# A change to a kernel

A Trainium2 kernel in Tile. Each change is traced through the code before it is run; then its result is given, and at the end why.

## The inputs

From the reference program:

~~~python
D_MODEL = 1024
BATCH = 1
SEQ = 1024
DEPTH = 1
DEC_BATCH = 8
DEC_SEQ = 1
PAST_LEN = 8192
PAGE_SIZE = 128
RMS_EPS = 1e-6
SC_DIM = D_MODEL
SC_WIDTH = 3
SSM_D_INNER = 2 * D_MODEL
SSM_HEAD_DIM = 64
SSM_HEADS = SSM_D_INNER // SSM_HEAD_DIM
SSM_STATE = 128
SSM_GROUPS = 4
SSM_CONV = 4
SSM_CHUNK = 128
SSM_CONV_DIM = SSM_D_INNER + 2 * SSM_GROUPS * SSM_STATE
MEM_LEN = 256
ATTN_HEADS = 4
ATTN_HEAD_DIM = D_MODEL // ATTN_HEADS
ATTN_DIM = ATTN_HEADS * ATTN_HEAD_DIM
N_BRANCHES = 3
FFN_HIDDEN = ((8 * D_MODEL // 3 + 255) // 256) * 256
IN_SIZES = (SC_DIM, SC_DIM, SC_DIM, SSM_D_INNER, SSM_CONV_DIM, SSM_HEADS, ATTN_DIM, N_BRANCHES * D_MODEL)
IN_COLS = sum(IN_SIZES)
kernel_name = 'hybrid_gated_conv_ssd_memattn_step'
~~~

The reference program's inputs, by name, type and shape:

~~~text
x_prompt: float32 [1, 1024, 1024]
x_sample: float32 [8, 1, 1024]
mem_prompt: float32 [1, 256, 1024]
cache_mem_k: float32 [1, 8, 256, 4, 256]
cache_mem_v: float32 [1, 8, 256, 4, 256]
state_conv: float32 [1, 8, 2, 1024]
state_ssm_conv: float32 [1, 8, 3, 3072]
state_ssm: float32 [1, 8, 32, 64, 128]
norm_mix_w: float32 [1, 1024]
w_in: float32 [1, 1024, 12320]
sc_conv_w: float32 [1, 3, 1024]
w_sc_out: float32 [1, 1024, 1024]
ssm_conv_w: float32 [1, 4, 3072]
ssm_conv_b: float32 [1, 3072]
ssm_dt_bias: float32 [1, 32]
ssm_a_log: float32 [1, 32]
ssm_d: float32 [1, 32]
ssm_norm_w: float32 [1, 2048]
w_ssm_out: float32 [1, 2048, 1024]
norm_mem_w: float32 [1, 1024]
w_mem_k: float32 [1, 1024, 1024]
w_mem_v: float32 [1, 1024, 1024]
w_attn_o: float32 [1, 1024, 1024]
w_merge_o: float32 [1, 1024, 1024]
norm_ffn_w: float32 [1, 1024]
w_ffn_gate: float32 [1, 1024, 2816]
w_ffn_up: float32 [1, 1024, 2816]
w_ffn_down: float32 [1, 2816, 1024]
norm_final_w: float32 [1024]
~~~

## The kernel

This version passes the check below. Parts that the changes do not touch are left out, as marked.

~~~python
from collections import deque
from contextlib import ExitStack, nullcontext
import concourse.bass as bass
import concourse.tile as tile
from concourse import mybir
from concourse.masks import make_identity
from concourse._compat import with_exitstack
F32 = mybir.dt.float32
F32R = mybir.dt.float32r
AF = mybir.ActivationFunctionType
ALU = mybir.AluOpType
AX = mybir.AxisListType
PSUM = bass.MemoryType.PSUM
DRAM = bass.MemoryType.DRAM
P = 128
D = 1024
T = 1024
NS = 8
TT = T + NS
NCH = 3
CW = TT // NCH
HT = TT // 2
HC = HT // 2
# ... lines 24 to 30 left out
NCK = T // P
MEM = 256
AH = 4
FH = 2816
NF = FH // P
C_SCB, C_SCC, C_SCX, C_Z, C_XBC, C_DT, C_Q, C_G = 0, 1024, 2048, 3072, 5120, 8192, 8224, 9248
@with_exitstack
def tile_kernel(ctx: ExitStack, tc, a, o):
    nc = tc.nc
    V, S, G, PE, SY = nc.vector, nc.scalar, nc.gpsimd, nc.tensor, nc.sync
    def f32(t):
        return t.bitcast(F32)
# ... lines 43 to 48 stand in the diff
    dp = ctx.enter_context(tc.tile_pool(name="scratch", bufs=1, space=DRAM))
    psm = ctx.enter_context(tc.tile_pool(name="psm", bufs=2, space=PSUM))
    mm_stack = ExitStack()
    pmm = [None]
    def mm_ps(name):
        return pmm[0].tile([P, NCH, 512], F32, tag="mm", name=name)
    def sm_ps(name):
        return psm.tile([P, 512], F32, tag="sm", name=name)
    def dram(name, shape):
        return dp.tile(shape, F32, tag=name, name=name)
    def act_tile(part, name, dt=F32R, shape=(P, TT)):
        return ap_.tile(list(shape), dt, tag=part, name=name)
    THIRDS = ((252, 0, 260), (512, 260, 772), (1024, 772, TT))
    def flat(ps):
        return ps.rearrange("p n c -> p (n c)")[:, 252 : 252 + TT]
    def thirds(ps, x):
        f = ps.rearrange("p n c -> p (n c)")
        for at, lo, hi in THIRDS:
            yield f[:, at : at + hi - lo], x[:, lo:hi]
    ident = cp.tile([P, P], F32, tag="ident", name="ident")
# ... lines 69 to 75 stand in the diff
    )
    root = cp.tile([P, 1], F32, tag="root", name="root")
    S.activation(root, ones[:, 0:1], AF.Sqrt)
    prm = cp.tile([P, 208], F32, tag="prm", name="prm")
    PC = {}
    def rsqrt(pool, out, src, n, shape, name):
        v = pool.tile(shape, F32, tag="rs_v" + name, name="rs_v")
        t = pool.tile(shape, F32, tag="rs_t" + name, name="rs_t")
        V.tensor_scalar(v, src, 1.0 / n, EPS, op0=ALU.mult, op1=ALU.add)
        ins = S.activation(t, v, AF.Sqrt)
        V.reciprocal(out, t)
        V.tensor_mul(t, out, out)
        V.scalar_tensor_tensor(t, v, -0.5, t, op0=ALU.mult, op1=ALU.mult)
        V.scalar_tensor_tensor(out, t, 1.5, out, op0=ALU.add, op1=ALU.mult)
        return ins.ins
    def minus_two_roots(v, r, t):
        S.activation(t, v, AF.Ln)
        S.activation(r, t, AF.Exp, scale=-0.5)
        S.activation(t, r, AF.Square)
        V.tensor_mul(t, v, t)
        V.scalar_tensor_tensor(t, t, -3.0, r, op0=ALU.add, op1=ALU.mult)
    prev = {}
    def in_turn(key, ins):
        if key in prev:
            tc.add_manual_dep(
                ins.ins, prev[key].name,
                mybir.DependencyInfo(mybir.DependencyClass.NoSync, mybir.DependencyReason.DATA),
                reason="in_turn",
            )
        prev[key] = ins.ins
    loaded = {}
    def load_raw(src, name):
        raw = wp.tile([P, 1024], F32, tag="raw", name=name + "r")
        if len(src.shape) == 3:
            in_turn("raw", SY.dma_start(raw.rearrange("p (k c) -> p k c", k=src.shape[1]), src))
        else:
            in_turn("raw", SY.dma_start(raw, src))
# ... lines 113 to 124 left out
    def weights(src, name):
# ... lines 126 to 128 left out
        hi = wp.tile([P, 1024], F32R, tag="whi", name=name + "h")
        lo = wp.tile([P, 1024], F32R, tag="wlo", name=name + "l")
        in_turn("hi", S.copy(hi, raw))
        in_turn("lo", V.tensor_sub(lo, raw, f32(hi)))
        return hi, lo
    def ev_tile(name, shape=(P, TT + 4), dt=F32):
        return ev.tile(list(shape), dt, tag="ev", name=name)
    def split_act(src, name):
        hi = act_tile("ah", name + "h")
        lo = act_tile("al", name + "l")
        S.copy(hi, src)
        V.tensor_sub(lo, src, f32(hi))
        return hi, lo
    pend = deque()
    def tick():
        if pend:
            f = pend.popleft()
            if f is not None:
                f()
    def flush():
        while pend:
            tick()
    pace = [3, 0.0]
    seam, owed = [], []
    def gemm(w, acts, name, width=P, off=0):
        hi, lo = w
        ps = mm_ps(name)
# ... lines 156 to 160 left out
        for k, (ah, al) in enumerate(acts):
# ... lines 162 to 164 left out
                owed.pop()()
            for _ in range(marks.count(k)):
                tick()
            ks = slice(k * width + off, k * width + off + P)
            for i, (wt, x) in enumerate(((hi, ah), (hi, al), (lo, ah))):
                for po, xc in thirds(ps, x):
                    PE.matmul(po, wt[:, ks], xc, start=(k == 0 and i == 0), stop=(k == nk - 1 and i == 2))
        return ps
    def wblock(w, col):
        return w[:, col : col + P].rearrange("(k p) c -> p k c", p=P)
    HS = [slice(0, HT), slice(HT, TT)]
# ... lines 176 to 184 stand in the diff
        f = hv(ps)
        for lo, hi in HALF:
            yield f[:, lo:hi], x[:, at + lo : at + hi]
    def st_raw(src, name):
        raw = wp.tile([P, 1024], F32, tag="raw", name=name)
        in_turn("raw", SY.dma_start(raw.rearrange("p (k c) -> p k c", k=KD), src))
        return raw
    def st_split(src, name, n=1024):
        hi = wp.tile([P, 1024], F32R, tag="whi", name=name + "h")
        lo = wp.tile([P, 1024], F32R, tag="wlo", name=name + "l")
        in_turn("hi", S.copy(hi[:, :n], src))
        in_turn("lo", V.tensor_sub(lo[:, :n], src, f32(hi)[:, :n]))
        return hi, lo
    def st_ps(tag, name):
        return pst[0].tile([P, 2, 512], F32, tag=tag, name=name)
    def st_prod(forms, ps, w, off, f, start):
        for kt in range(4):
            xh, xl = forms[f][kt]
            ks = slice(off + kt * P, off + (kt + 1) * P)
            for i, (wt, x) in enumerate(((w[0], xh), (w[0], xl), (w[1], xh))):
                for po, xc in halves_of(ps, x):
                    PE.matmul(
                        po, wt[:, ks], xc, start=(start and kt == 0 and i == 0), stop=(kt == 3 and i == 2),
                        skip_group_check=True,
                    )
    def st_early(blocks, forms):
        for first in range(0, len(blocks), 3):
            held = []
            for i, (src1, nm, out, keep) in enumerate(blocks[first : first + 3]):
                wA = st_split(st_raw(src1, f"{nm}Er"), f"{nm}E")
                ps = st_ps(f"m{i}", f"{nm}e")
                o1 = out()
                st_prod(forms, ps, wA, 0, "B11", True)
                S.copy(o1[:, HS[1]], hv(ps))
                held.append((wA, ps, o1, keep))
            for wA, ps, o1, keep in held:
# ... lines 221 to 236 stand in the diff
        return sb
    def st_sums2(*args):
        return st_split(st_adds2(*args), f"{args[3]}T")
    def st_begin(src1, src2, nm, sums):
        raw1, raw2 = st_raw(src1, f"{nm}r1"), st_raw(src2, f"{nm}r2")
        wA = st_split(raw1, f"{nm}A")
        sa = sums(f"{nm}sa")
        V.tensor_add(sa[:, :512], raw2[:, :512], raw2[:, 512:])
        V.tensor_add(sa[:, 512:], sa[:, :512], raw1[:, :512])
        wS = st_split(sa, f"{nm}S")
        return raw1, raw2, sa, wA, wS
    def strassen(src1, src2, forms, nm, sums, outs, early=None, after_t3=None, ready=None, hook=None, add=False, begun=None, mid=None):
        if begun is not None:
# ... lines 250 to 256 stand in the diff
            st_prod(forms, ps, w, off, f, start)
        def put(o, ps):
            if add:
                V.tensor_tensor(o, hv(ps), o, op=ALU.add)
            else:
                S.copy(o, hv(ps))
        o11, o12, o21, o22 = outs()
        if early is None:
            pc = st_ps(tags[2], f"{nm}{tags[2]}")
            if begun is None:
                wA = st_split(raw1, f"{nm}A")
            prod(pa, wA, 0, "B11", True)
        else:
            tick()
        if ready is not None:
            raw1, raw2, sa, wS, wT = ready
        elif early is not None:
            raw1, raw2, sa, wS = st_sums(src1, src2, nm, sums, freed[0])
        else:
            if begun is None:
                sa = sums(f"{nm}sa")
                V.tensor_add(sa[:, :512], raw2[:, :512], raw2[:, 512:])
                V.tensor_add(sa[:, 512:], sa[:, :512], raw1[:, :512])
                wS = st_split(sa, f"{nm}S")
            put(o11, pa)
        if ready is None:
            sb = st_adds2(raw1, raw2, sa, nm, sums)
# ... lines 284 to 287 left out
        prod(pb, wS, 0, "T1", True)
        put(o22, pb)
        prod(pa, wS, 512, "nT2", early is not None)
        if early is None:
            put(o12, pa)
            prod(pc, wA, 512, "B21", True)
            V.tensor_tensor(o11, hv(pc), o11, op=ALU.add)
        else:
            S.copy(o21, o12)
            V.tensor_sub(o22, o22, o12)
            freed[0] = V.tensor_tensor(o12, hv(pa), o12, op=ALU.add).ins
        if mid is not None:
            mid()
        if ready is None:
            wT = st_split(sb, f"{nm}T")
        tick()
        prod(pa, wT, 0, "T3", False)
        if after_t3 is not None:
            after_t3()
        V.tensor_tensor(o22, o22, hv(pa), op=ALU.subtract)
        prod(pb, wT, 512, "B22", False)
        V.tensor_tensor(o12, o12, hv(pb), op=ALU.subtract)
        tick()
        wD = st_split(raw2[:, 512:], f"{nm}D", 512)
        prod(pa, wD, 0, "T4", False)
        if early is not None:
            V.tensor_tensor(o21, hv(pa), o21, op=ALU.add)
            return o21
        return hv(pa)
    def split_to(hi, lo, src, behind=None):
        S.copy(hi, src)
        with nullcontext() if behind is None else tc.issue_after(behind):
            V.tensor_sub(lo, src, f32(hi))
    xT_d = dram("xT_d", [KD, P, TT])
    sc_d = dram("sc_d", [8, P, TT])
    yb_d = dram("yb_d", [16, P, TT])
    at_d = dram("at_d", [8, P, TT])
    gt_d = dram("gt_d", [24, P, TT])
    mg_d = dram("mg_d", [KD, P, TT])
    yr_d = dram("yr_d", [KD, P, TT])
    yg_d = dram("yg_d", [KD, P, TT])
    xs_d = dram("xs_d", [24, P, TT])
    zs_d = dram("zs_d", [16, P, TT])
    r_d = dram("r_d", [1, TT])
    x2_d = dram("x2_d", [KD, P, TT])
# ... lines 333 to 338 stand in the diff
    ac_d = dram("ac_d", [GROUPS, NCK, HPG, P])
    ea_d = dram("ea_d", [GROUPS, NCK, HPG, P])
# ... lines 341 to 349 stand in the diff
    ch_stack = ExitStack()
    ch = ch_stack.enter_context(tc.tile_pool(name="ch", bufs=1))
    h_sc = ch.tile([P, 8, 16], F32, tag="h_sc", name="h_sc")
    h_xc = ch.tile([P, 24, 24], F32, tag="h_xc", name="h_xc")
    xn = [(act_tile("ah", f"xnh{k}"), act_tile("al", f"xnl{k}")) for k in range(KD)]
    xw = [act_tile(("ah", "al")[k % 2], f"xw{k}", F32) for k in range(KD)]
    with tc.tile_pool(name="p0", bufs=1) as p0, tc.tile_pool(name="pop", bufs=1, space=PSUM) as pop:
        ps_b0, ps_c0 = (
            [pop.tile([P, 512], F32, tag=f"{n}{i}", name=f"ps_{n}{i}") for i in range(3)] for n in ("B", "C")
        )
        xin = []
        def load_x(i):
            t = ev_tile(f"x{i}", (P, D)) if i < 5 else p0.tile([P, D], F32, tag=f"x{i}", name=f"x{i}")
            SY.dma_start(t, a["x_prompt"][0, i * P : (i + 1) * P, :])
            xin.append(t)
        for i in range(2):
            load_x(i)
        for col, name in ((16 * P, "wB0"), (20 * P, "wC0")):
            loaded[name] = load_raw(wblock(w_in, C_XBC + col), name)
        w_dt = load_raw(wblock(w_in, C_DT), "wdt")
        for i in range(2, NCK):
            load_x(i)
        xs_sb = p0.tile([NS, D], F32, tag="xs", name="xs_sb")
# ... lines 373 to 376 left out
        ps = sm_ps("ps_mix")
# ... lines 378 to 381 left out
        at = 0
        for key, src, n in (
            ("mem", a["norm_mem_w"], 8),
            ("ffn", a["norm_ffn_w"], 8),
# ... lines 386 to 389 left out
        ):
# ... lines 391 to 395 left out
            done = 0
# ... lines 397 to 418 left out
        def part(g):
# ... lines 420 to 424 left out
        def to_xn(g, k, ps):
            hi, lo = xn[k]
# ... lines 427 to 473 left out
        def first_weights(ins, cast):
# ... lines 475 to 477 left out
                hi = wp.tile([P, 1024], F32R, tag="whi", name=name + "h")
# ... lines 479 to 481 left out
            for raw, hi in ws:
                lo = wp.tile([P, 1024], F32R, tag="wlo", name="wl")
                with tc.issue_after(ins):
                    in_turn("lo", V.tensor_sub(lo, raw, f32(hi)))
                yield hi, lo
        def first_products(g, k):
            c, n = part(g), parts[g][1]
            ah, al = xn[k]
            ks = slice(k * P, (k + 1) * P)
            for ps, (wh, wl) in ((ps_b0, w_b0), (ps_c0, w_c0)):
                bank, at_c = places[g]
                po = ps[bank][:, at_c : at_c + n]
# ... lines 494 to 537 left out
        for u, ps in zip(firsts, (ps_b0, ps_c0)):
# ... lines 539 to 545 left out
        for u, ps in zip(firsts, (ps_b0, ps_c0)):
# ... lines 547 to 552 left out
        ps = sm_ps(f"ps_h{nr}_{q0}")
# ... lines 554 to 574 left out
        ps = sm_ps("ps_dtT")
# ... lines 576 to 589 left out
        V.tensor_scalar(mx, x0, 0.0, None, op0=ALU.max)
        V.scalar_tensor_tensor(u, x0, -1.0, x0, op0=ALU.mult, op1=ALU.min)
        S.activation(u, u, AF.Exp)
        V.tensor_scalar(z, u, 2.0, None, op0=ALU.add)
# ... lines 594 to 599 left out
        V.scalar_tensor_tensor(q, q, 1.0, z, op0=ALU.add, op1=ALU.mult)
        V.scalar_tensor_tensor(dt_flat, q, 2.0, mx, op0=ALU.mult, op1=ALU.add)
# ... lines 602 to 608 left out
        ps = sm_ps("ps_ac")
# ... lines 610 to 624 left out
        for half in range(2):
# ... lines 626 to 635 left out
    def dt_sample():
# ... lines 637 to 642 left out
        ps = sm_ps("ps_ex")
        for i in range(4):
            exs = pd_.tile([NS, 1024], F32, tag="wide", bufs=2, name=f"exs{i}")
            val = dtT[:NS, 8, :] if i < 2 else esm
            hv = val[:, (i % 2) * 16 : (i % 2) * 16 + 16]
# ... lines 648 to 658 left out
    def conv(acc, u, hist, key, ct, nt, taps, bias):
        w = [par(key, j * nt + ct) for j in range(taps)]
        hv = hist[:, ct, :].rearrange("p (b j) -> p b j", j=taps - 1)
# ... lines 662 to 673 left out
    def sc_pairs(ct):
        accs = []
        for i in (ct, ct + 1):
# ... lines 677 to 681 left out
            pa = strassen(
# ... lines 683 to 694 left out
        pend.extend([steps.popleft() for _ in range(2)])
# ... lines 696 to 698 left out
        pa = strassen(
# ... lines 700 to 726 left out
    def xbc_pair(c1, c2, after_t3=None):
# ... lines 728 to 731 left out
        pa = strassen(
# ... lines 733 to 739 left out
        ps = proj(C_Z + i * P, f"z{i}")
# ... lines 741 to 743 left out
    def plain_pair(col, dst, i, nm, func, hook=None, after_t3=None):
# ... lines 745 to 748 left out
        pa = strassen(
# ... lines 750 to 764 left out
    def sp_tile(shape, tag, name, bufs=2, at="ssd"):
        return pool[at].tile(shape, F32, tag=tag, bufs=bufs, name=name)
    def bc_rows():
        ps = sm_ps("psbc")
# ... lines 769 to 782 left out
        samp[p] = act_tile(("ah", "al")[p % 2], f"st{p}", F32), samp["r"]
# ... lines 784 to 820 left out
        pend.extend([steps.popleft() for _ in range(n)])
        pair()
        assert not pend
    def ssd_pieces(g, xg, bcg, hold):
# ... lines 825 to 874 left out
        def second(c):
# ... lines 876 to 881 left out
            if c > 0:
                po = sm_ps("po" + nm)
# ... lines 884 to 889 left out
            py = sm_ps("py" + nm)
# ... lines 891 to 900 left out
        def third(c):
# ... lines 902 to 908 left out
            else:
                s_new = state["next"]
                ins = V.tensor_tensor(s_new, pss, s_new, op=ALU.add)
# ... lines 912 to 962 left out
        zs = act_tile(("ah", "al")[t % 2], f"zs{g}{t}", F32)
# ... lines 964 to 984 left out
    def group_norm(g, xg, hold):
# ... lines 986 to 1004 left out
        def scale(ts):
# ... lines 1006 to 1013 left out
        for half in range(2):
# ... lines 1015 to 1021 left out
    pfx = pa_stack.enter_context(tc.tile_pool(name="xfx", bufs=3, side="right"))
# ... lines 1023 to 1032 left out
    def fx_tile(part, name, shape):
        return pfx.tile(list(shape), F32R, tag=part, name=name)
# ... lines 1035 to 1039 left out
        for kt in (k0, k0 + 1):
            split_to(*xforms[f][kt], raw(kt))
    def make_forms():
        for k0 in (0, 2):
            for kt in (k0, k0 + 1):
                b11, b12, _, _ = halves(kt)
                V.tensor_sub(b11, b12, b11)
            split_form("T1", k0, fx_tile, lambda kt: halves(kt)[0])
        for k0 in (0, 2):
            for kt in (k0, k0 + 1):
                b11, b12, _, b22 = halves(kt)
                V.tensor_sub(raw3[kt // 2][:, HS[kt % 2]], b22, b12)
                V.tensor_sub(b22, b11, b22)
            split_form("nT2", k0, fx_tile if k0 == 0 else act_tile, lambda kt: halves(kt)[3])
    def make_forms4():
        for k0 in (0, 2):
            for kt in (k0, k0 + 1):
                _, _, b21, b22 = halves(kt)
                V.scalar_tensor_tensor(b21, b22, -1.0, b21, op0=ALU.mult, op1=ALU.subtract)
            split_form("T4", k0, act_tile, lambda kt: halves(kt)[2])
    def again(rb):
        ts = []
        for kt in range(4):
            if kt % 2 == 0:
                ts.append(ev_tile(f"again{kt}"))
            b12 = ts[-1][:, HS[kt % 2]]
# ... lines 1066 to 1087 left out
        ps = sm_ps(f"ps_mt{m}{half}")
# ... lines 1089 to 1092 left out
    def mem_split(m, half, ps):
        hi, lo = memT[m]
# ... lines 1095 to 1104 left out
        for half in range(2):
            mem_split(m, half, pss[half])
    pss_kv = []
    def kv_block(j, q):
# ... lines 1109 to 1115 left out
        for k2 in range(2):
            k = q * 2 + k2
            ks = slice(k2 * 512, (k2 + 1) * 512)
# ... lines 1119 to 1140 left out
        for kt in range(4):
# ... lines 1142 to 1146 left out
    st_stack = ExitStack()
# ... lines 1148 to 1188 left out
    def load_group(g):
        xg, bcg, _ = groups[g]
        for i, part in ((16, "ah"), (20, "al")):
# ... lines 1192 to 1195 left out
            t = act_tile(("ah", "al")[i % 2], f"x{g}{i}", F32)
# ... lines 1197 to 1202 left out
        for kt in range(4):
# ... lines 1204 to 1210 left out
        pool[name] = ssd.enter_context(tc.tile_pool(name=name, bufs=2, side="right"))
# ... lines 1212 to 1236 left out
        nm = f"{i}{m}"
# ... lines 1238 to 1247 left out
        ps = gemm(weights(wblock(w, m * P), f"wo{nm}"), acts, f"po{nm}")
# ... lines 1249 to 1262 left out
    for i, (src, w) in enumerate(ins[:3]):
# ... lines 1264 to 1281 left out
        pend.append(lambda g=g, hold=hold: [z_load(g, t, hold) for t in range(2)])
# ... lines 1283 to 1300 left out
        ps = sm_ps(f"pcs{w}_{q}")
# ... lines 1302 to 1308 left out
        states.append(lambda q=q: conv_state(tail_xc, q, 11, o["p_xconv"][0, 0], o["s_xconv"][0, :, 2, :], 3))
    att_stack = ExitStack()
    at = att_stack.enter_context(tc.tile_pool(name="att", bufs=2))
    if True:
# ... lines 1313 to 1417 left out
        def a_scores(h, l2):
# ... lines 1419 to 1421 left out
            for i in range(2):
                ls = slice((l2 * 2 + i) * P, (l2 * 2 + i + 1) * P)
                po = ps[:, i * MEM : (i + 1) * MEM]
# ... lines 1425 to 1435 left out
                heads[h][1] = [(act_tile("ah", f"pTh{h}{m}"), act_tile("al", f"pTl{h}{m}")) for m in range(2)]
# ... lines 1437 to 1449 left out
        def a_out(h, dk):
            ot = ev_tile(f"ot{h}{dk}")
            ds = slice(h * 256 + dk * P, h * 256 + (dk + 1) * P)
            for n in range(2):
# ... lines 1454 to 1460 left out
                S.copy(ot[:, c], ps)
            S.dma_start(at_d[2 * h + dk, :, :T], ot[:, :T])
# ... lines 1463 to 1466 left out
        for h in range(AH):
            for l2 in range(LAG + 4):
                late = [(a_probs, h, l2 - LAG)] if l2 >= LAG else []
                pieces.append(late + ([(a_scores, h, l2)] if l2 < 4 else []))
            if h + 1 < AH:
                pieces.append([(a_load, h + 1)])
            pieces.append([(a_out, h, 0)])
            pieces.append([(a_out, h, 1)])
            if h == 1:
                pieces.extend([[], [], [], []])
        at_ = 2
        for b in range(NS):
            for fs in (
                [(s_query, b), (s_keys, b, 0)], [(s_keys, b, 1)], [(s_scores, b, 0)], [(s_scores, b, 1)]
            ):
                pieces[at_].extend(fs)
# ... lines 1483 to 1485 left out
        for b in range(NS):
            late += [[(s_out, b)], [(states[b],)] if b < 4 else []]
        late += [[], [(s_back,)]]
        pieces.extend([] for _ in range(at_ + len(late) - len(pieces)))
        for i, fs in enumerate(late):
            pieces[at_ + i].extend(fs)
        def run(fs):
            for f, *args in fs:
                f(*args)
        pend.extend(lambda fs=fs: run(fs) for fs in pieces)
        pace[:] = len(pend) / (len(outs) - 1.4) + 1e-6, 0.0
        while pend:
# ... lines 1498 to 1503 stand in the diff
        while len(outs) > 1:
            run_next(outs)
    def big(name):
        return ph2.tile([P, TT], F32, tag="big", bufs=8, name=name)
    merged = []
    out_in(at_d)
    for m in range(KD):
        w = weights(wblock(a["w_attn_o"][0], m * P), f"wo3{m}")
        if m + 1 < KD:
            loaded[f"wo3{m + 1}"] = load_raw(wblock(a["w_attn_o"][0], (m + 1) * P), f"wo3{m + 1}")
        merged.append(big(f"mg{m}"))
# ... lines 1515 to 1519 left out
        ps = gemm(w, acts, f"po3{m}")
# ... lines 1521 to 1523 left out
    aux_stack = ExitStack()
    auxp = aux_stack.enter_context(tc.tile_pool(name="aux", bufs=3))
# ... lines 1526 to 1530 left out
    def norm_half(half, sq):
        rfs[half] = out = ev_tile(f"rf{half}")
        t, r = sq[:, :HT], sq[:, HT:TT]
        pss = [sm_ps(f"psf{half}{n}")[:, :HC] for n in range(2)]
        cs = [slice(n * HC, (n + 1) * HC) for n in range(2)]
        for ps, c in zip(pss, cs):
            PE.matmul(ps, ones, sq[:, c], start=True, stop=True)
        for ps, c in zip(pss, cs):
            S.activation(t[:, c], ps, AF.Ln, bias=root)
        S.activation(r, t, AF.Exp, scale=-0.5)
        S.activation(t, r, AF.Square)
        for ps, c in zip(pss, cs):
            V.scalar_tensor_tensor(t[:, c], ps, EPS, t[:, c], op0=ALU.add, op1=ALU.mult)
        V.scalar_tensor_tensor(out[:, :HT], t, -3.0, r, op0=ALU.add, op1=ALU.mult)
    def normed(m, half):
        t = x2[m][:, HS[half]]
        V.scalar_tensor_tensor(t, t, par("ffn", m), rfs[half][:, :HT], op0=ALU.mult, op1=ALU.mult)
        return t
    forms = {}
    fx = {}
    def form(f, kt, src, behind=None):
        if kt % 2 == 0:
            mk = fx.get(f) or (lambda part, nm: act_tile(part, nm, shape=(P, 2, HT)))
            pair = (mk("ah", f"{f}{kt}h"), mk("al", f"{f}{kt}l"))
            forms.setdefault(f, []).extend(tuple(t[:, i, :] for t in pair) for i in range(2))
        split_to(*forms[f][kt], src, behind)
# ... lines 1557 to 1563 stand in the diff
            xt = aux(f"xT{half}{m}")
            SY.dma_start(xt[:, :HT], xT_d[m][:, HS[half]])
            wh, wl = weights(wblock(a["w_merge_o"][0], m * P), f"wm{half}{m}")
            if half == 0:
                x2[m] = big(f"x2_{m}")
            t = x2[m][:, HS[half]]
            def merge_part(out, ns):
                for k, (ah, al) in enumerate(mg):
                    if k in (0, 3, 6) and ns[0] == 0:
                        tick()
                    ks = slice(k * P, (k + 1) * P)
                    for i, (wt, x) in enumerate(((wh, ah), (wh, al), (wl, ah))):
                        for n, po in zip(ns, out):
                            lo, hi = HALF[n]
                            PE.matmul(
                                po, wt[:, ks], x[:, half * HT + lo : half * HT + hi],
                                start=(k == 0 and i == 0), stop=(k == KD - 1 and i == 2),
                            )
            if half == 1 and m == KD - 1:
                for n, (lo, hi) in enumerate(HALF):
                    ps = sm_ps(f"pm{half}{m}{n}")[:, : hi - lo]
                    merge_part([ps], (n,))
                    V.tensor_tensor(t[:, lo:hi], ps, xt[:, lo:hi], op=ALU.add)
            else:
                ps = mm_ps(f"pm{half}{m}")
                merge_part([hv(ps)[:, lo:hi] for lo, hi in HALF], (0, 1))
                V.tensor_tensor(t, hv(ps), xt[:, :HT], op=ALU.add)
            if m == 0:
                S.activation(sq[:, :HT], t, AF.Square)
            else:
                S.activation(xt[:, :HT], t, AF.Square)
                V.tensor_add(sq[:, :HT], sq[:, :HT], xt[:, :HT])
            S.dma_start(x2_d[m][:, HS[half]], t)
        if half == 0:
            pend.extend([None, None] + [lambda sq=sq: norm_half(0, sq)] + [None])
            for kt in range(4):
                pend.extend([lambda kt=kt: form_first(kt), None, lambda kt=kt: form_second(kt), None])
        else:
            flush()
            norm_half(1, sq)
    aux_stack.close()
    mm_stack.close()
    st_stack = ExitStack()
# ... lines 1607 to 1613 stand in the diff
    for i, (nm, j) in enumerate(((n, j) for j in range(4) for n in "gu")):
        def keep(t, i=i, key=(nm, j)):
            if i == 0:
                early[key] = t
            else:
                early[key] = e_d[i - 1]
                S.dma_start(e_d[i - 1], t)
        blocks.append(
            (wblock(ffn[nm], j * P), f"{nm}{j}", lambda nm=nm, j=j: ev_tile(f"{nm}{j}e")[:, :TT], keep)
        )
    st_early(blocks, forms)
    for kt in range(4):
        b12, b11 = normed(kt, 1), x2[kt][:, HS[0]]
        V.tensor_sub(b11, b12, b11)
        form("T1", kt, b11)
    ev_sums = lambda n: ev_tile(n, (P, 1024))
    g0 = st_sums(wblock(ffn["g"], 0), wblock(ffn["g"], 9 * P), "g0", ev_sums)
    for kt in range(4):
        t1, b22 = x2[kt][:, HS[0]], normed(kt + 4, 1)
        V.tensor_sub(t1, t1, b22)
        form("nT2", kt, t1)
    for kt in range(4):
        b12, b22 = x2[kt][:, HS[1]], x2[kt + 4][:, HS[1]]
        V.tensor_sub(b12, b22, b12)
        form("T3", kt, b12)
    g0 = (*g0, st_sums2(*g0[:3], "g0", ev_sums))
    for kt in range(4):
        form("B22", kt, x2[kt + 4][:, HS[1]])
    def last_forms():
# ... lines 1643 to 1648 stand in the diff
        e = early.get((nm, j))
        def outs():
            if (nm, j) == ("g", 0):
                o.append(e)
            else:
                o.append(big(f"{nm}{j}o1"))
                if e is not None:
                    SY.dma_start(o[0], e)
            o.append(big(f"{nm}{j}o2"))
            return tuple(t[:, c] for t in o for c in HS)
        src = ffn[nm]
        pa = strassen(
            wblock(src, j * P), wblock(src, j2 * P), forms, f"{nm}{j}",
            ev_sums, outs, e, ready=g0 if (nm, j) == ("g", 0) else None,
            mid=last_forms if (nm, j) == ("g", 0) else None,
        )
        return o[0], o[1], pa
    PARTS = (1, 11)
# ... lines 1667 to 1673 stand in the diff
        S.activation(s2[:, HS[0]], pa, AF.Silu, scale=-1.0)
        u1, u2, pa = hidden_pair("u", j, j2)
        V.tensor_mul(s1, s1, u1)
        V.tensor_mul(s2[:, HS[1]], s2[:, HS[1]], u2[:, HS[1]])
        V.scalar_tensor_tensor(s2[:, HS[0]], pa, -1.0, s2[:, HS[0]], op0=ALU.mult, op1=ALU.mult)
        if j2 != j + 4:
            SY.dma_start(h_d[j], s1)
            SY.dma_start(h_d[j2], s2)
            continue
        (b11, b12), (b21, b22) = ([t[:, c] for c in HS] for t in (s1, s2))
        (t1, t3_), (t2, t4) = ([t[:, c] for c in HS] for t in (u1, u2))
        V.tensor_sub(t1, b12, b11)
        V.tensor_sub(t2, t1, b22)
# ... lines 1687 to 1693 stand in the diff
        return split_act(t[:, :TT], f"h{j}")
    def w_down(js, m2, tiles):
        nk = len(js)
        n = nk * 256
        src = a["w_ffn_down"][0, js[0] * P : (js[-1] + 1) * P, m2 * 256 : (m2 + 1) * 256]
        t = wp.tile([P, 1024], F32, tag="raw", name=f"wd{js[0]}{m2}r")
        SY.dma_start(t[:, :n].rearrange("p (k c) -> p k c", k=nk), src.rearrange("(k p) c -> p k c", p=P))
        hi, lo = tiles
        S.copy(hi[:, :n], t[:, :n])
        V.tensor_sub(lo[:, :n], t[:, :n], f32(hi)[:, :n])
        return hi, lo
    def hidden_forms(part, fs, names):
        for name in names:
            f = NAMES.index(name)
            for i in (0, 2):
                t = ev_tile(f"{name}{part}{i}")
                SY.dma_start(
                    t[:, :TT].rearrange("p (k c) -> p k c", k=2),
                    hf_d[f, 4 * part + i : 4 * part + i + 2].rearrange("k p c -> p k c"),
                )
                mk = fx["T4"] if name == "T4" else lambda tag, nm: act_tile(tag, nm, shape=(P, 2, HT))
                hi, lo = (mk(tag, f"{name}{part}{i}{tag}") for tag in ("ah", "al"))
                split_to(hi, lo, t[:, :TT].rearrange("p (k c) -> p k c", k=2))
                fs.setdefault(name, []).extend((hi[:, n, :], lo[:, n, :]) for n in range(2))
    def down_src(part, m):
        return tuple(
            a["w_ffn_down"][0, PARTS[part] * P : (PARTS[part] + 8) * P, (m + i) * P : (m + i + 1) * P].rearrange(
                "(k p) c -> p k c", p=P
            )
            for i in range(2)
        )
    def down_pairs(part, fs, begun):
        for m in range(0, KD, 2):
            pa = strassen(
                *down_src(part, m), fs, f"d{part}{m}", ev_sums,
                lambda m=m: tuple(x2[m + i][:, c] for i in range(2) for c in HS), add=True,
                begun=begun if m == 0 else None,
            )
            o21 = x2[m + 1][:, HS[0]]
            V.tensor_tensor(o21, o21, pa, op=ALU.subtract)
    def residual(m):
        t = ev_tile(f"x2r{m}")
        SY.dma_start(t[:, :TT], x2_d[m])
        V.tensor_add(x2[m], x2[m], t[:, :TT])
    for part, js in enumerate(([0], [9, 10])):
        hl = [hidden(j) for j in js]
        cols = 1024 // len(js)
        rows = a["w_ffn_down"][0, js[0] * P : (js[-1] + 1) * P].rearrange("(k p) c -> p k c", p=P)
        ws = [weights(rows[:, :, c : c + cols], f"wd{js[0]}{c}") for c in range(0, D, cols)]
        fs = {}
        hidden_forms(part, fs, NAMES[:3])
        begun = st_begin(*down_src(part, 0), f"d{part}0", ev_sums)
        tags = ("m0", "m1", "m2") if count[0] % 2 == 0 else ("m2", "m1", "m0")
        puts = []
        for m in range(KD):
            if not part:
                x2[m] = big(f"x3_{m}")
            for half in range(2):
                ps = st_ps(tags[(2 * m + half) % 3], f"pd{part}{m}{half}")
                for k, (ah, al) in enumerate(hl):
                    ks = slice(k * cols + m * P % cols, k * cols + m * P % cols + P)
                    wh, wl = ws[m * P // cols]
                    for i, (wt, x) in enumerate(((wh, ah), (wh, al), (wl, ah))):
                        for po, xc in halves_of(ps, x, half * HT):
                            PE.matmul(po, wt[:, ks], xc, start=(k == 0 and i == 0), stop=(k == len(hl) - 1 and i == 2))
                t = x2[m][:, HS[half]]
                if part:
                    V.tensor_tensor(t, hv(ps), t, op=ALU.add)
                elif m == 0:
# ... lines 1763 to 1768 stand in the diff
        with nullcontext() if part else tc.issue_after(puts[7]):
            hidden_forms(part, fs, NAMES[4:])
        if not part:
            pend.extend([None] * 3 + [lambda m=m: residual(m) for m in range(KD)] + [None])
        down_pairs(part, fs, begun)
        assert not pend
    pst_stack.close()
    st_stack.close()
    pmm[0] = ctx.enter_context(tc.tile_pool(name="pmm3", bufs=2, space=PSUM))
    fin = ctx.enter_context(tc.tile_pool(name="fin", bufs=1))
# ... lines 1779 to 1782 left out
    def w_last(m2):
        wd.append(w_down(js, m2, (act_tile("ah", f"wl{m2}h"), act_tile("al", f"wl{m2}l"))))
    for m2 in range(4):
        w_last(m2)
# ... lines 1787 to 1792 left out
    def out_rows(tiles, yts):
        i0, nt = tiles[0], len(tiles)
        s2 = st[:, 2 * i0 : 2 * (i0 + nt)].rearrange("p (t h) -> p t h", h=2)
        V.tensor_tensor(ss[:, i0 : i0 + nt], s2[:, :, 0], s2[:, :, 1], op=ALU.add)
        rsqrt(fin, rst[:, i0 : i0 + nt], ss[:, i0 : i0 + nt], D, [P, nt], f"f{i0}")
        for i, n, yt in yts:
            if i < 4:
                V.tensor_scalar(yt[:n, :], yt[:n, :], rst[:n, i : i + 1], None, op0=ALU.mult)
            else:
                S.activation(yt[:n, :], yt[:n, :], AF.Copy, scale=rst[:n, i : i + 1])
            SY.dma_start(o["y_p"][0, i * P : (i + 1) * P, :] if i < NCK else o["y_s"][:, 0, :], yt[:n, :])
    def finish(tiles):
        yts = []
        for i in tiles:
            n = P if i < NCK else NS
# ... lines 1808 to 1818 left out
    def row_products(i, parts, hl):
        cs = slice(i * P, (i + 1) * P)
        for ps, b0, nb in parts:
            for j in range(nb):
                po = ps[:, j * 256 : (j + 1) * 256]
                wh, wl = wd[b0 + j]
                for k, (ah, al) in enumerate(hl):
                    ks = slice(k * 256, (k + 1) * 256)
# ... lines 1827 to 1864 left out
        V.scalar_tensor_tensor(r, s_, 1.5, r, op0=ALU.add, op1=ALU.mult)
# ... lines 1866 to 1872 left out
    for n3, (c0, c1, tiles) in enumerate(
        ((5 * P, TT, (5, 6, 7, 8)), (0, 384, (0, 1, 2)))
    ):
        w = c1 - c0
        for ms in ((0, 1), (2, 3, 4), (5, 6, 7)) if n3 == 0 else ((0, 1, 2), (3, 4, 5), (6, 7)):
# ... lines 1878 to 1882 left out
            for k, (ah, al) in enumerate(hl):
                for m, pb in zip(ms, pbs):
                    wh, wl = wd[m // 2]
                    ks = slice(k * 256 + (m % 2) * P, k * 256 + (m % 2) * P + P)
# ... lines 1887 to 1905 left out
def kernel(**inputs):
# ... lines 1907 to 1913 left out
    for name in _INS:
        x = _np.ascontiguousarray(inputs[name])
        arrays[f"in_{name}_dram"] = x
        ins[name] = nc.dram_tensor(f"in_{name}_dram", x.shape, _mybir.dt.from_np(x.dtype), kind="ExternalInput").ap()
    for name, shape in _OUTS:
        outs[name] = nc.dram_tensor(f"out_{name}_dram", shape, F32, kind="ExternalOutput").ap()
# ... lines 1920 to 1923 left out
~~~

## The check

Each version is built for the chip and then run in the instruction-level simulator with its race detector on. The run must end, and the outputs must be finite and agree with the reference within bounds. A version can fail by a data race, a semaphore race, a deadlock, NaN or inf, wrong values, a read of memory that it has not written, or a refusal by the build. The simulator fills memory that was never written with NaN and refuses most reads of bytes that still belong to an earlier tile. Tile gives a tile its slot at its first write; tiles of one tag take their slots in the order in which the code first writes them, while other ready work may be reordered; a deadlock over slots is found when the kernel is built. The race detector takes semaphore waits and drains, with what follows from them, as order. Queue order serves between TensorE's matmuls and transposes, except in the row-tile case below; on another engine it does not order a compute instruction's write after an earlier compute instruction's read, whatever the distance. It also counts as data races, when nothing orders them, two engines on one PSUM bank and 32-partition quadrant, reads included; two matmuls from different row tiles of one tiling mode into one bank and quadrant; and two Pool instructions in which different Q7 cores both read or both write the same 16 partitions, the cores being counted from each operand's start partition. A wait on an engine's compute instruction covers its earlier compute instructions. Most reads of SBUF or PSUM bytes last written under another tensor's name are refused, padding included.

## Change 1, to the kernel above

~~~diff
--- before.py
+++ after.py
@@ -43,6 +43,8 @@
     def bc(ap, shape):
         return ap.to_broadcast(shape)
     cp = ctx.enter_context(tc.tile_pool(name="const", bufs=1))
+    cx_stack = ExitStack()
+    cx = cx_stack.enter_context(tc.tile_pool(name="const2", bufs=1, side="right"))
     wp = ctx.enter_context(tc.tile_pool(name="weights", bufs=3))
     ap_ = ctx.enter_context(tc.tile_pool(name="acts", bufs=12))
     ev = ctx.enter_context(tc.tile_pool(name="ev", bufs=5))
@@ -69,7 +71,7 @@
     make_identity(nc, ident)
     ones = cp.tile([P, P], F32, tag="ones", name="ones")
     V.memset(ones, 1.0)
-    tri = cp.tile([P, P], F32, tag="tri", name="tri")
+    tri = cx.tile([P, P], F32, tag="tri", name="tri")
     G.affine_select(
         out=tri, in_=ones, pattern=[[1, P]], compare_op=ALU.is_ge, fill=0.0,
         base=0, channel_multiplier=-1,
@@ -176,9 +178,11 @@
     pst = [None]
     freed = [None]
     count = [0]
+    last_tags = [None]
     def b3(t, n):
         return t.rearrange("p (a b) -> p a b", a=n)
     HALF = ((0, 256), (256, HT))
+    LW = 260
     def hv(ps):
         return ps.rearrange("p n c -> p (n c)")[:, 256 : 256 + HT]
     def halves_of(ps, x, at=0):
@@ -221,16 +225,19 @@
                 st_prod(forms, ps, wA, 512, "B21", False)
                 S.copy(o1[:, HS[0]], hv(ps))
                 keep(o1)
+    adder = [V]
+    def plus(out, x, y):
+        return adder[0].tensor_tensor(out, x, y, op=ALU.add)
     def st_sums(src1, src2, nm, sums, behind=None):
         raw1, raw2 = st_raw(src1, f"{nm}r1"), st_raw(src2, f"{nm}r2")
         sa = sums(f"{nm}sa")
         with nullcontext() if behind is None else tc.issue_after(behind):
-            V.tensor_add(sa[:, :512], raw2[:, :512], raw2[:, 512:])
-        V.tensor_add(sa[:, 512:], sa[:, :512], raw1[:, :512])
+            plus(sa[:, :512], raw2[:, :512], raw2[:, 512:])
+        plus(sa[:, 512:], sa[:, :512], raw1[:, :512])
         return raw1, raw2, sa, st_split(sa, f"{nm}S")
     def st_adds2(raw1, raw2, sa, nm, sums):
         sb = sums(f"{nm}sb")
-        V.tensor_add(sb[:, :512], raw1[:, :512], raw2[:, :512])
+        plus(sb[:, :512], raw1[:, :512], raw2[:, :512])
         V.scalar_tensor_tensor(
             sb[:, 512:], sa[:, 512:], -1.0, raw1[:, 512:], op0=ALU.mult, op1=ALU.subtract
         )
@@ -250,7 +257,7 @@
             raw1, raw2, sa, wA, wS = begun
         elif ready is None and early is None:
             raw1, raw2 = st_raw(src1, f"{nm}r1"), st_raw(src2, f"{nm}r2")
-        tags = ("m0", "m1", "m2") if count[0] % 2 == 0 else ("m2", "m1", "m0")
+        tags = last_tags[0] = ("m0", "m1", "m2") if count[0] % 2 == 0 else ("m2", "m1", "m0")
         count[0] += 1
         pa, pb = (st_ps(t, f"{nm}{t}") for t in tags[:2])
         def prod(ps, w, off, f, start):
@@ -333,6 +340,8 @@
     h_d = dram("h_d", [NF, P, TT])
     hf_d = dram("hf_d", [7, 8, P, HT])
     e_d = dram("e_d", [7, P, TT])
+    lr_d = dram("lr_d", [2, 4, P, HT])
+    lf_d = dp.tile([2, 5, P, 4, HC], F32R, tag="lf_d", name="lf_d")
     q_d = dram("q_d", [8, P, TT])
     k_d = dram("k_d", [2, P, D])
     v_d = dram("v_d", [2, P, D])
@@ -341,9 +350,9 @@
     bc_d = dram("bc_d", [GROUPS, NS, 2, P])
     qs_d = dram("qs_d", [NS, D])
     os_d = dram("os_d", [NS, D])
-    tail_sc = cp.tile([P, 1, 10, 8], F32, tag="tail_sc", name="tail_sc")
-    tail_xc = cp.tile([P, 3, 11, 8], F32, tag="tail_xc", name="tail_xc")
-    qs = cp.tile([P, 8, NS], F32, tag="qs", name="qs")
+    tail_sc = cx.tile([P, 1, 10, 8], F32, tag="tail_sc", name="tail_sc")
+    tail_xc = cx.tile([P, 3, 11, 8], F32, tag="tail_xc", name="tail_xc")
+    qs = cx.tile([P, 8, NS], F32, tag="qs", name="qs")
     w_in = a["w_in"][0]
     ph1 = ExitStack()
     cn = ph1.enter_context(tc.tile_pool(name="cn", bufs=1))
@@ -1498,6 +1507,7 @@
             run_next(outs)
         pace[:] = 3, 0.0
         att_stack.close()
+        cx_stack.close()
         ph2 = ctx.enter_context(tc.tile_pool(name="ph2", bufs=1))
         assert not pend
         outs.append(Step(wblock(a["w_attn_o"][0], 0), "wo30", None))
@@ -1557,7 +1567,9 @@
     def form_first(kt):
         form("B11", kt, normed(kt, 0))
     def form_second(kt):
-        form("B21", kt, normed(kt + 4, 0))
+        b21 = normed(kt + 4, 0)
+        SY.dma_start(lr_d[0, kt], b21)
+        form("B21", kt, b21)
     for half in range(2):
         sq = ev_tile(f"sq{half}")
         for m in range(KD):
@@ -1607,7 +1619,10 @@
     pst_stack = ExitStack()
     pst[0] = pst_stack.enter_context(tc.tile_pool(name="pst", bufs=1, space=PSUM))
     pfx = st_stack.enter_context(tc.tile_pool(name="fx", bufs=2))
-    fx["T4"] = lambda part, nm: pfx.tile([P, 2, HT], F32R, tag=part, name=nm)
+    pstg = st_stack.enter_context(tc.tile_pool(name="stage", bufs=1))
+    def ring_tile(name):
+        return pfx.tile([P, 4 * LW], F32R, tag="ring", bufs=4, name=name)
+    fx["T4"] = lambda part, nm: ring_tile(nm)[:, :TT].rearrange("p (k c) -> p k c", k=2)
     ffn = {"g": a["w_ffn_gate"][0], "u": a["w_ffn_up"][0]}
     early = {}
     blocks = []
@@ -1643,6 +1658,7 @@
         for kt in range(4):
             t2, b21 = x2[kt][:, HS[0]], x2[kt + 4][:, HS[0]]
             V.scalar_tensor_tensor(t2, t2, -1.0, b21, op0=ALU.mult, op1=ALU.subtract)
+            SY.dma_start(lr_d[1, kt], t2)
             form("T4", kt, t2, freed[0])
     def hidden_pair(nm, j, j2):
         o = []
@@ -1667,7 +1683,182 @@
     NAMES = ("B11", "T1", "nT2", "B21", "T3", "B22", "T4")
     pairs = [(0, 9)] + [(p + i, p + i + 4) for p in PARTS for i in range(4)] + [(10, 19), (20, 21)]
     hs = {}
-    for n, (j, j2) in enumerate(pairs):
+    leaf_tiles = {}
+    def leaf_forms(l):
+        xy = []
+        def fetch():
+            for i in range(2):
+                t = ev_tile(f"lr{l}{i}")
+                xy.append(t[:, :TT].rearrange("p (k h c) -> p k h c", k=2, h=2))
+                SY.dma_start(b3(t[:, :TT], 2), lr_d[l, 2 * i : 2 * i + 2].rearrange("k p c -> p k c"))
+        def b(i, j):
+            return xy[i - 1][:, :, j - 1, :]
+        def put(i, src):
+            if i < 5:
+                t = pstg.tile([P, 4, HC], F32R, tag="stage", name=f"lf{l}{i}")
+            else:
+                t = leaf_tiles[l, i] = act_tile(("ah", "al")[i % 2], f"lf{l}{i}", shape=(P, 4, HC))
+            S.copy(t[:, 0:2, :], src)
+            V.tensor_sub(t[:, 2:4, :], src, f32(t)[:, 0:2, :])
+            if i < 5:
+                SY.dma_start(lf_d[l, i], t)
+        def t1():
+            V.tensor_sub(b(1, 1), b(1, 2), b(1, 1))
+            put(1, b(1, 1))
+        def t2():
+            V.tensor_sub(b(1, 1), b(1, 1), b(2, 2))
+            put(2, b(1, 1))
+        def t3():
+            V.tensor_sub(b(1, 2), b(2, 2), b(1, 2))
+            put(4, b(1, 2))
+        def t4():
+            V.scalar_tensor_tensor(b(1, 1), b(1, 1), -1.0, b(2, 1), op0=ALU.mult, op1=ALU.subtract)
+            put(6, b(1, 1))
+        return [
+            fetch, lambda: put(0, b(1, 1)), t1, t2, lambda: put(3, b(2, 1)), t3, lambda: put(5, b(2, 2)), t4,
+        ]
+    w_count = [0]
+    def w_half(src, name):
+        n = src.shape[-1]
+        t = wp.tile([P, 1024], F32R, tag=("whi", "wlo")[w_count[0] % 2], name=name)
+        w_count[0] += 1
+        in_turn("hi", S.copy(t[:, :n], src))
+        in_turn("lo", V.tensor_sub(t[:, 512 : 512 + n], src, f32(t)[:, :n]))
+        return t[:, :512], t[:, 512:]
+    ring = deque()
+    wanted = deque((l, i) for _ in range(4, len(pairs)) for l in range(2) for i in range(5))
+    def ring_load():
+        if wanted:
+            l, i = wanted.popleft()
+            t = ring_tile(f"rg{l}{i}").rearrange("p (a c) -> p a c", a=4)[:, :, :HC]
+            SY.dma_start(t, lf_d[l, i])
+            ring.append(t)
+    def leaf_prod(po, w, at, l, i, start):
+        t = ring.popleft() if i < 5 else leaf_tiles[l, i]
+        for k in range(2):
+            ks = slice(at + k * P, at + (k + 1) * P)
+            for n, (wt, x) in enumerate(((w[0], t[:, k, :]), (w[0], t[:, 2 + k, :]), (w[1], t[:, k, :]))):
+                PE.matmul(
+                    po, wt[:, ks], x, start=(start and k == 0 and n == 0), stop=(k == 1 and n == 2),
+                    skip_group_check=True,
+                )
+        if i < 5:
+            ring_load()
+    def leaf_begin(l, n):
+        j = pairs[n][l]
+        nm = f"l{l}{n}"
+        t1, t2 = (ev_tile(f"{nm}{i}", (P, 1024)) for i in "ab")
+        c = slice(j * P, (j + 1) * P)
+        for i in range(2):
+            r = slice((4 + 2 * i) * P, (6 + 2 * i) * P)
+            SY.dma_start(
+                b3(t1[:, 768 * i : 768 * i + 256], 2), ffn["g"][r, c].rearrange("(k p) c -> p k c", p=P)
+            )
+        SY.dma_start(b3(t2[:, 512:], 4), ffn["u"][4 * P : 8 * P, c].rearrange("(k p) c -> p k c", p=P))
+        plus(t1[:, 256:512], t2[:, 512:768], t2[:, 768:])
+        plus(t1[:, 512:768], t1[:, 256:512], t1[:, :256])
+        plus(t2[:, :256], t1[:, :256], t2[:, 512:768])
+        plus(t2[:, 256:512], t1[:, 512:768], t1[:, 768:])
+        return t1, t2
+    def leaf(l, n, tiles, og, ou, after):
+        nm = f"l{l}{n}"
+        t1, t2 = tiles
+        (g1, g2), (u1, u2) = ((t[:, :HC], t[:, HC:]) for t in (og, ou))
+        pa = sm_ps(f"{nm}pa")[:, :HC]
+        def add(o, ps):
+            V.tensor_tensor(o, ps, o, op=ALU.add)
+        def sub(o, ps):
+            V.tensor_tensor(o, o, ps, op=ALU.subtract)
+        def fresh(i):
+            return sm_ps(f"{nm}pb{i}")[:, :HC]
+        w = w_half(t1[:, :512], f"{nm}w1")
+        leaf_prod(pa, w, 0, l, 0, True)
+        add(g1, pa)
+        pb = fresh(1)
+        leaf_prod(pb, w, 256, l, 1, True)
+        add(u2, pb)
+        sub(g2, pb)
+        yield
+        w = w_half(t1[:, 512:], f"{nm}w2")
+        leaf_prod(pa, w, 0, l, 2, False)
+        add(g2, pa)
+        pb = fresh(3)
+        leaf_prod(pb, w, 256, l, 3, True)
+        add(g1, pb)
+        yield
+        w = w_half(t2[:, :512], f"{nm}w3")
+        leaf_prod(pa, w, 0, l, 4, False)
+        sub(u2, pa)
+        pb = fresh(5)
+        leaf_prod(pb, w, 256, l, 5, True)
+        add(g2, pb)
+        yield
+        w = w_half(t2[:, 768:], f"{nm}w4")
+        leaf_prod(pa, w, 0, l, 6, False)
+        sub(u1, pa)
+        after()
+    def chain(i, src1, src2, nm, o):
+        at = 2 * (i + 1) % 3
+        pa, pb = (st_ps(last_tags[0][(at + n) % 3], f"{nm}c{n}") for n in range(2))
+        raw1, raw2 = st_raw(src1, f"{nm}r1"), st_raw(src2, f"{nm}r2")
+        w = w_half(raw1[:, :512], f"{nm}A")
+        sa = ev_sums(f"{nm}sa")
+        plus(sa[:, :512], raw2[:, :512], raw2[:, 512:])
+        plus(sa[:, 512:], sa[:, :512], raw1[:, :512])
+        plus(raw1[:, :512], raw1[:, :512], raw2[:, :512])
+        plus(raw1[:, 512:], raw1[:, 512:], sa[:, 512:])
+        o11, o12, o21, o22 = (t[:, c] for t in o for c in HS)
+        st_prod(forms, pa, w, 0, "B11", True)
+        S.copy(o11, hv(pa))
+        yield
+        w = w_half(sa[:, :512], f"{nm}S")
+        st_prod(forms, pb, w, 0, "T1", True)
+        S.copy(o22, hv(pb))
+        yield
+        w = w_half(sa[:, 512:], f"{nm}S2")
+        st_prod(forms, pa, w, 0, "nT2", False)
+        V.tensor_tensor(o12, hv(pa), o22, op=ALU.subtract)
+        yield
+        w = w_half(raw1[:, :512], f"{nm}T")
+        st_prod(forms, pa, w, 0, "T3", False)
+        V.tensor_tensor(o22, o22, hv(pa), op=ALU.subtract)
+        S.copy(o21, hv(pa))
+        yield
+        w = w_half(raw1[:, 512:], f"{nm}U")
+        st_prod(forms, pb, w, 0, "B22", True)
+        V.tensor_tensor(o12, hv(pb), o12, op=ALU.add)
+    def store_pair(n, f, t):
+        SY.dma_start(hf_d[f, n - 1], t)
+    def first_done(n, s1, s2, u1, u2):
+        j, j2 = pairs[n]
+        S.activation(s1, s1, AF.Silu)
+        V.tensor_mul(s1, s1, u1)
+        if j2 != j + 4:
+            SY.dma_start(h_d[j], s1)
+            return
+        (b11, b12), b22 = (s1[:, c] for c in HS), s2[:, HS[1]]
+        t1, t3_ = (u1[:, c] for c in HS)
+        V.tensor_sub(t1, b12, b11)
+        V.tensor_sub(t3_, b22, b12)
+        for f, t in ((0, b11), (1, t1), (4, t3_), (5, b22)):
+            store_pair(n, f, t)
+    def second_done(n, s1, s2, u1, u2):
+        j, j2 = pairs[n]
+        S.activation(s2[:, HS[0]], s2[:, HS[0]], AF.Silu, scale=-1.0)
+        V.scalar_tensor_tensor(s2[:, HS[0]], u2[:, HS[0]], -1.0, s2[:, HS[0]], op0=ALU.mult, op1=ALU.mult)
+        if j2 != j + 4:
+            SY.dma_start(h_d[j2], s2)
+            return
+        t1, b21, b22 = u1[:, HS[0]], s2[:, HS[0]], s2[:, HS[1]]
+        t2, t4 = (u2[:, c] for c in HS)
+        V.tensor_sub(t2, t1, b22)
+        V.scalar_tensor_tensor(t4, t2, -1.0, b21, op0=ALU.mult, op1=ALU.subtract)
+        for f, t in ((2, t2), (3, b21), (6, t4)):
+            store_pair(n, f, t)
+    for n, (j, j2) in enumerate(pairs[:4]):
+        if n == 1:
+            adder[0] = G
+            pend.extend(leaf_forms(0) + leaf_forms(1))
         s1, s2, pa = hidden_pair("g", j, j2)
         S.activation(s1, s1, AF.Silu)
         S.activation(s2[:, HS[1]], s2[:, HS[1]], AF.Silu)
@@ -1687,7 +1878,40 @@
         V.tensor_sub(t3_, b22, b12)
         V.scalar_tensor_tensor(t4, t2, -1.0, b21, op0=ALU.mult, op1=ALU.subtract)
         for f, t in enumerate((b11, t1, t2, b21, t3_, b22, t4)):
-            SY.dma_start(hf_d[f, n - 1], t)
+            store_pair(n, f, t)
+    flush()
+    for _ in range(4):
+        ring_load()
+    jobs = deque()
+    ready = deque()
+    def leaf_next():
+        l, n, og, ou, after = jobs.popleft()
+        return leaf(l, n, ready.popleft(), og, ou, after)
+    for n in range(4, len(pairs)):
+        j, j2 = pairs[n]
+        tiles = []
+        for i, nm in enumerate("gu"):
+            o = [big(f"{nm}{j}o{h}") for h in (1, 2)]
+            tiles += o
+            side = leaf_next() if n > 4 else iter(())
+            for step, _ in enumerate(
+                chain(2 * (n - 4) + i, *(wblock(ffn[nm], x * P) for x in (j, j2)), f"{nm}{j}", o)
+            ):
+                next(side, None)
+                if step == 2 and (n > 4 or i):
+                    ready.append(leaf_begin(0, n) if i else leaf_begin(1, n - 1))
+            for _ in side:
+                pass
+            s2, u2 = tiles[1], o[1]
+            if i == 0:
+                S.activation(s2[:, HS[1]], s2[:, HS[1]], AF.Silu)
+            else:
+                V.tensor_mul(s2[:, HS[1]], s2[:, HS[1]], u2[:, HS[1]])
+        s1, s2, u1, u2 = tiles
+        done = (n, s1, s2, u1, u2)
+        jobs.append((0, n, s1[:, HS[0]], u1[:, HS[0]], lambda done=done: first_done(*done)))
+        jobs.append((1, n, s2[:, HS[0]], u2[:, HS[0]], lambda done=done: second_done(*done)))
+    count[0] = 0 if last_tags[0][0] == "m0" else 1
     def hidden(j):
         t = ev_tile(f"hr{j}")
         SY.dma_start(t[:, :TT], h_d[j])
@@ -1763,6 +1987,13 @@
                     V.tensor_copy(t, hv(ps))
                 else:
                     puts.append(S.copy(t, hv(ps)).ins)
+            if not part:
+                if m % 4 == 0:
+                    side = leaf_next()
+                if m == 1:
+                    ready.append(leaf_begin(1, len(pairs) - 1))
+                    adder[0] = V
+                next(side, None)
         count[0] += 1
         with nullcontext() if part else tc.issue_after(puts[3]):
             hidden_forms(part, fs, NAMES[3:4])
~~~

### Trace

**Step 1, the hunks in order.**
- Pool `const2` opens on the right side. `tri`, `tail_sc`, `tail_xc` and `qs` move into it, and it closes after `att_stack.close()`.
- `last_tags` and `LW = 260` appear. `plus` issues the sums through `adder[0]`.
- `strassen` records its tags.
- DRAM gains `lr_d` and `lf_d`. `form_second` stores B21 and `last_forms` stores T4.
- `fx` becomes a 4-slot `ring` tag, and a `stage` pool of one slot is added.
- Pairs 0 to 3 keep the old path. Pairs 4 to 10 use `chain`, with its B21 and T4 products deferred to `leaf`. The leaf uses `sm` PSUM, `ev` tiles, and `whi`/`wlo` tiles through `w_half`.
- In down part 0, leaf pieces follow each `m`.

**Step 2, moved constants.** Sizes per partition are `tri` 512, `tail_sc` 320, `tail_xc` 1056 and `qs` 256 bytes, 2144 in all. `stage` costs 4·258·4 = 4128. `ring` is 4·1040·4 = 16640 against the former 4·4128 = 16512. Net growth is about 2112 bytes, and the total cannot be formed from the printed lines. The visible use of `tail_xc` is in `states`, run from `pieces` before the close. Other readers may lie in omitted lines.

**Step 3, Pool sums.** `G.tensor_tensor` takes SBUF fp32 tiles only, never PSUM, so it is legal for that engine. Each sum works partition by partition, so of what Pool wrote, core k reads only what core k wrote. Readers on ScalarE and VectorE get Tile's semaphores.

**Step 4, chain algebra.** Let S1 = A21+A22 and s = S1+A11.
- `raw1[:, :512]` becomes A11+A21 after `w_half` and the `sa` sum have read it.
- `raw1[:, 512:]` becomes A12+s.
- `o12` is U2 − S1·T1, then + (A12+s)·B22. The old path subtracts a product with −s−A12, which is the same.
- `o22` is S1·T1 − U3 and `o21` is U3.

The missing terms are A12·B21 in `o11` and A22·T4 in `o21`. The signs agree with `scale=-1.0` later.

**Step 5, leaf algebra.** `t1` holds g-low, S1, s, g-high. `t2` holds S3, S4, u-low, u-high. The DMA targets are `t1[:, 0:256]`, `t1[:, 768:1024]` and `t2[:, 512:1024]`, and the four `plus` calls fill the rest before any read. Piece 1 gives g1 += A11·B11, u2 += S1·T1 and g2 −= S1·T1. Piece 2 adds U2 to g2 and A12·B21 to g1. Piece 3 subtracts U3 from u2 and adds S4·B22 to g2. Piece 4 has n = 256, reads only `[:256]` and `[512:768]`, and subtracts from u1. No unwritten column is read.

**Step 6, leaf operands.** `wanted` holds 7·2·5 = 70 entries. Fourteen leaves each pop five, and each pop of the ring is followed by a load until the entries run out. The four T4 ring tiles serve pairs up to 3, and then the first four loads replace them. `ring_tile` views stop at `:HC` with row step 260, inside 1040 elements, and the DMA fills all of 4×258.

**Step 7, `ah`/`al` slots.** Six forms take 12 of 12 slots. Two `leaf_tiles` per tag need room. B21 is read only in `st_early` for pairs 0 to 3, since `early` is set for each of them, and `chain` never names it. Its two slots per tag are therefore free before the leaf tiles are written.

**Step 8, queue pairing.** At n=4, i=1, step 2, `leaf_begin(0,4)` is queued. At n=5, i=0, job (0,4) takes it. Step 2 queues (1,4), taken at i=1. A middle trip, n=7, takes (0,6) and (1,6). At n=10 the leaves are (0,9) and (1,9), and (0,10) is prepared. Two jobs remain for down part 0: (0,10) starts at m=0 and (1,10) at m=4, each advancing one piece per `m`.

**Step 9, `sm` PSUM.** Leaf `pa` holds one slot and `pb` 1, 3, 5 pass through the other. Slots come from a free pool, so `pb` 3 takes what `pb` 1 left. Different tiles have different banks, so `start` on `pb` does not clear the bits of `pa`, by the bank-wide zero region of the Trainium skill's PSUM page.

**Step 10, `big` slots in the down phase.** There are eight slots. During the chains, n and n+1 together hold 4+4. On entering part 0, pair 9 has finished and pair 10 still holds `s1, s2, u1, u2`. The calls `x2[m] = big(...)` then claim slots:
- m=0 to 3 take the four free ones.
- m=4 needs one of pair 10's. The first to be freed are `s1` and `u1`, after `first_done`, at the end of leaf (0,10), whose fourth piece is traced at m=3.

Can that leaf proceed? It depends on its weights.

**Step 11, `whi`/`wlo` slots.** `wp` has `bufs=3`, and neither tag overrides it. Before the `m` loop, part 0 writes in code order:
- `ws`: one `weights` call, as `cols` = 1024. It takes one `whi` and one `wlo`.
- `st_begin`: `wA = st_split(raw1, ...)`, one of each.
- `wS = st_split(sa, ...)`, one of each.

All three slots of both tags are now taken. `ws` is read by every `pd0{m}{half}` product through m=7. `wA` and `wS` are read only in `down_pairs`. Leaf (0,10) piece 1 calls `w_half`, a fourth tile of `whi` or `wlo`. First writes of one tag keep code order, so it cannot precede `wS`. It waits for `ws`, `wA` or `wS` to be released.

**Step 12, does any release come without the leaf?** `ws` needs m=7 finished. The `pd` tiles rotate over three single-slot tags. Tile number 8 (m=4, half 0) must be evacuated by `S.copy(t, hv(ps))` into `x2[4]`, which has no slot. Tile 11 reuses its tag, so the `pd` products stop at m=5. The `down_pairs` tiles use the same `m0` to `m2` tags after the `pd` tiles in code order, so `wA` and `wS` are not released early either. The cycle is: `x2[4]` waits for `s1` or `u1`, which wait for leaf (0,10). That leaf waits for a weight slot, which waits for the `pd` products of m=7 or for `down_pairs`. Those wait for the evacuation into `x2[4]`. Reordering ready work cannot break it, as every edge is a slot or a data edge.

**Step 13, could part 0 have a spare slot?** The three weight tiles are live at once in the old code too, but there no further `whi` was needed inside the loop. In part 1, `ws` is two tiles and `wS` waits for the first, harmlessly, since the loop does not need it. Only part 0 has a loop that needs a fourth tile. The omitted lines 126 to 128 precede `weights`' own tiles and cannot remove them.

**Step 14, weighing.** Leaf arithmetic, ring counts and PSUM slots hold by the printed lines. The SBUF total is unformed with about 2 KiB of growth, which leaves a small chance of a space refusal. The slot cycle of steps 10 to 12 holds on every schedule. The forecast is a deadlock over slots, found when the kernel is built.

Verdict before the run: it deadlocks (chance of passing: 12 in 100).

### Result

The version was refused by the build.

~~~text
ValueError: only gpsimd can initiate dmas that cast (dtypes that differ, or float32r to float32r), but attempted to cast in_=AP(tensor=Tile(name='lf00_19839', shape=VecI64([128, 4, 258]), dtype=dt.float32r, base_partition=0, manual_sbuf_range=None, manual_base_name=None, donated_from=None), offset=0, ap=[[1032, 128], [258, 4], [1, 258]], const_val=None, runtime_checks=(), dep_tracking_offset=None) to out=AP(tensor=Tile(name='lf_d_103', shape=VecI64([2, 5, 128, 4, 258]), dtype=dt.float32r, base_partition=0, manual_sbuf_range=None, manual_base_name=None, donated_from=None), offset=0, ap=[[1032, 128], [258, 4], [1, 258]], const_val=None, runtime_checks=(), dep_tracking_offset=None)
  line 310, in strassen: tick()
  line 149, in tick: f()
  line 1718, in <lambda>: fetch, lambda: put(0, b(1, 1)), t1, t2, lambda: put(3, b(2, 1)), t3, lambda: put(5, b(2, 2)), t4,
  line 1704, in put: SY.dma_start(lf_d[l, i], t)
~~~

## Trying a fix

The message refuses `SY.dma_start(lf_d[l, i], t)` in `put`: both sides are float32r, [128, 4, 258], a cast that only gpsimd may start. The change declared `lf_d` as F32R; `ring_load` repeats the slip inwards. `lf_d` becomes F32 and `f32(t)` is stored; `G` loads, so the matmul tiles are still written as float32r. Two faults lie behind it. The chain loop rebinds `o`, the outputs that `out_rows` reads as `o["y_p"]`, to a list of two tiles, so the list is renamed. Steps 10 to 12 also hold: `ws`, `wA` and `wS` fill `whi` and `wlo` before leaf (0,10), for which `x2[4]` waits. Only `down_pairs` uses `begun`, so `st_begin` moves behind the loop, leaving the leaves two slots per tag.

~~~diff
--- before.py
+++ after.py
@@ -342,5 +342,5 @@
     e_d = dram("e_d", [7, P, TT])
     lr_d = dram("lr_d", [2, 4, P, HT])
-    lf_d = dp.tile([2, 5, P, 4, HC], F32R, tag="lf_d", name="lf_d")
+    lf_d = dram("lf_d", [2, 5, P, 4, HC])
     q_d = dram("q_d", [8, P, TT])
     k_d = dram("k_d", [2, P, D])
@@ -1702,5 +1702,5 @@
             V.tensor_sub(t[:, 2:4, :], src, f32(t)[:, 0:2, :])
             if i < 5:
-                SY.dma_start(lf_d[l, i], t)
+                SY.dma_start(lf_d[l, i], f32(t))
         def t1():
             V.tensor_sub(b(1, 1), b(1, 2), b(1, 1))
@@ -1732,5 +1732,5 @@
             l, i = wanted.popleft()
             t = ring_tile(f"rg{l}{i}").rearrange("p (a c) -> p a c", a=4)[:, :, :HC]
-            SY.dma_start(t, lf_d[l, i])
+            G.dma_start(t, lf_d[l, i])
             ring.append(t)
     def leaf_prod(po, w, at, l, i, start):
@@ -1892,9 +1892,9 @@
         tiles = []
         for i, nm in enumerate("gu"):
-            o = [big(f"{nm}{j}o{h}") for h in (1, 2)]
-            tiles += o
+            made = [big(f"{nm}{j}o{h}") for h in (1, 2)]
+            tiles += made
             side = leaf_next() if n > 4 else iter(())
             for step, _ in enumerate(
-                chain(2 * (n - 4) + i, *(wblock(ffn[nm], x * P) for x in (j, j2)), f"{nm}{j}", o)
+                chain(2 * (n - 4) + i, *(wblock(ffn[nm], x * P) for x in (j, j2)), f"{nm}{j}", made)
             ):
                 next(side, None)
@@ -1903,5 +1903,5 @@
             for _ in side:
                 pass
-            s2, u2 = tiles[1], o[1]
+            s2, u2 = tiles[1], made[1]
             if i == 0:
                 S.activation(s2[:, HS[1]], s2[:, HS[1]], AF.Silu)
@@ -1967,5 +1967,4 @@
         fs = {}
         hidden_forms(part, fs, NAMES[:3])
-        begun = st_begin(*down_src(part, 0), f"d{part}0", ev_sums)
         tags = ("m0", "m1", "m2") if count[0] % 2 == 0 else ("m2", "m1", "m0")
         puts = []
@@ -1995,4 +1994,5 @@
                     adder[0] = V
                 next(side, None)
+        begun = st_begin(*down_src(part, 0), f"d{part}0", ev_sums)
         count[0] += 1
         with nullcontext() if part else tc.issue_after(puts[3]):
~~~

The store no longer casts, the 70 ring loads cast from gpsimd, and `o` keeps the outputs. Leaf (0,10) frees `s1` and `u1` for `x2[4]` and `x2[5]`, and leaf (1,10) frees `s2` and `u2` for the last two. `ws` plus two leaf tiles fit three slots per tag. No SBUF space is added. The unformed SBUF total, a slot cycle elsewhere and the handling of the gpsimd loads remain as risks; a pass is somewhat likelier than not. Chance of passing: 60 in 100.

The patched version passed the check.

The run confirms that the three mends together build and pass; the patched version was not run on a chip. It cures the cast refusal. No run tested the `st_begin` move alone, so the slot cycle remains unproven. That move gives up preparing `begun` ahead of the products, in part 1 too. The load leaves the sync queue. With `f32(t)` as its destination it would not cast either.

## Why change 1 failed

By the Trainium skill's DMA page, a float32r source is read as float32, so a float32r destination always casts, and casting belongs to SWDGE. Before the change, the printed DMAs moved `F32` tiles, and float32r tiles were written by ScalarE and VectorE only. The second fault, which is read from the code and which no message reports, is Python scope: an assignment in the kernel's body replaces `o` for every nested function that reads it later.

On a chip. The build refuses this version, so no program exists and nothing reaches a chip.

The trace in hindsight. Step 6, "leaf operands", checked the size and row step of the ring load but never its dtypes or issuing engine. Step 3 tested operand legality only for the Pool sums. Step 1 listed `lf_d` without its `F32R`, and no step visited the store in `put`. The contrast was printed: `dram` allocates `F32`, while `lf_d` bypasses it.

Step 14 ranked a slot cycle first. A cast refusal is raised as the instruction is written, during pair 1, long before down part 0. The deadlock of steps 10 to 12 was not reached on the failing version. The patched version moves `st_begin` and builds, which does not show that the move was needed.

A further fault was missed: no step noticed that `o = [big(f"{nm}{j}o{h}") for h in (1, 2)]` rebinds the kernel's outputs, which `out_rows` still reads by name.

To carry over. When a change adds a DMA that touches a float32r tile, check the dtype on both sides and the issuing engine: dtypes that differ cast, and a float32r destination casts even from float32r, so a sync-engine transfer needs a float32 view on both sides.
